# Routing tail of the grouped MoE: block-to-expert table computed one block per partition and spread by a matmul, with the round counts released ahead of it

A Trainium2 kernel in raw Bass, reviewed for correctness before it was run.

## The reference

~~~python
import math
import jax, jax.numpy as jnp
from jax import lax
import numpy as np
D_MODEL = 1024
BATCH = 1
SEQ = 512
DEPTH = 2
GRID_W = 64
GLA_HEADS = 4
GLA_DK = 64
GLA_DV = 128
GLA_RANK = 16
GLA_TAU = 16.0
GLA_CHUNK = 64
NA_HEADS = 8
NA_DH = 64
WIN_H = 8
WIN_W = 16
Q_BLOCK_W = 16
K_BLOCK_W = 32
N_EXPERTS = 32
N_GROUPS = 4
EXPERTS_PER_GROUP = N_EXPERTS // N_GROUPS
TOP_K = 2
D_EXPERT = 512
MOE_BLOCK = 128
GLA_QK_W = GLA_HEADS * GLA_DK
GLA_V_W = GLA_HEADS * GLA_DV
NA_W = NA_HEADS * NA_DH
MIX_W = GLA_V_W + NA_W
IN_W = 2 * GLA_QK_W + 2 * GLA_V_W + 2 * GLA_RANK + 3 * NA_W
EPS = 1e-6
NEG = -1e30
kernel_name = "hybrid_gla_natten_grouped_moe_encoder"
def _split_points():
    widths = [GLA_QK_W, GLA_QK_W, GLA_V_W, GLA_V_W, GLA_RANK, GLA_RANK, NA_W, NA_W, NA_W]
    pts, acc = [], 0
    for w in widths[:-1]:
        acc += w
        pts.append(acc)
    return pts
def rms_norm(x, g):
    xf = x.astype(jnp.float32)
    y = xf * lax.rsqrt(jnp.mean(xf * xf, axis=-1, keepdims=True) + EPS)
    return (y * g.astype(jnp.float32)).astype(x.dtype)
def _heads(t, n):
    b, s, _ = t.shape
    return t.reshape(b, s, n, -1).transpose(0, 2, 1, 3)
def gla_scan(q, k, v, log_a, strict):
    B, H, T, dk = q.shape
    dv = v.shape[-1]
    C = GLA_CHUNK
    nc = T // C
    def chunks(t):
        return jnp.moveaxis(t.reshape(B, H, nc, C, t.shape[-1]), 2, 0)
    qc, kc, vc, ac = chunks(q), chunks(k), chunks(v), chunks(log_a)
    bc = jnp.cumsum(ac, axis=-2)
    mask = jnp.tril(jnp.ones((C, C), dtype=bool), -1 if strict else 0)
    def step(S, inp):
        q_, k_, v_, b_ = inp
        diff = b_[:, :, :, None, :] - b_[:, :, None, :, :]
        decay = jnp.exp(jnp.where(mask[:, :, None], diff, -jnp.inf))
        scores = jnp.sum(q_[:, :, :, None, :] * k_[:, :, None, :, :] * decay, axis=-1)
        o = (jnp.einsum('bhij,bhje->bhie', scores, v_)
             + jnp.einsum('bhid,bhde->bhie', q_ * jnp.exp(b_), S))
        b_last = b_[:, :, -1:, :]
        S_new = (jnp.exp(b_last[:, :, 0, :])[..., None] * S
                 + jnp.einsum('bhjd,bhje->bhde', k_ * jnp.exp(b_last - b_), v_))
        return S_new, o
    S0 = jnp.zeros((B, H, dk, dv), jnp.float32)
    _, o = lax.scan(step, S0, (qc, kc, vc, bc))
    return jnp.moveaxis(o, 0, 2).reshape(B, H, T, dv)
def _na_indices(rows):
    kh = min(WIN_H, rows)
    r = np.arange(rows)
    row_start = np.clip(r - kh // 2, 0, rows - kh)
    key_rows = row_start[:, None] + np.arange(kh)
    n_cb = GRID_W // Q_BLOCK_W
    q_cols = np.arange(n_cb)[:, None] * Q_BLOCK_W + np.arange(Q_BLOCK_W)
    col_start = np.clip(q_cols - WIN_W // 2, 0, GRID_W - WIN_W)
    blk_start = np.clip(np.arange(n_cb) * Q_BLOCK_W - WIN_W // 2, 0, GRID_W - K_BLOCK_W)
    key_cols = blk_start[:, None] + np.arange(K_BLOCK_W)
    col_ok = ((key_cols[:, None, :] >= col_start[:, :, None])
              & (key_cols[:, None, :] < col_start[:, :, None] + WIN_W))
    L = kh * K_BLOCK_W
    tok = (key_rows[:, None, :, None] * GRID_W + key_cols[None, :, None, :]).reshape(rows, n_cb, L)
    mask = np.broadcast_to(col_ok[:, :, None, :], (n_cb, Q_BLOCK_W, kh, K_BLOCK_W)).reshape(n_cb, Q_BLOCK_W, L)
    rel_r = key_rows - r[:, None] + WIN_H - 1
    rel_c = np.clip(key_cols[:, None, :] - q_cols[:, :, None] + WIN_W - 1, 0, 2 * WIN_W - 2)
    full = (rows, n_cb, Q_BLOCK_W, kh, K_BLOCK_W)
    ri = np.broadcast_to(rel_r[:, None, None, :, None], full).reshape(rows, n_cb, Q_BLOCK_W, L)
    ci = np.broadcast_to(rel_c[None, :, :, None, :], full).reshape(rows, n_cb, Q_BLOCK_W, L)
    return tok, mask, ri, ci
def neighborhood_attention(q, k, v, rpb):
    B, H, T, dh = q.shape
    rows = T // GRID_W
    tok, mask, ri, ci = _na_indices(rows)
    n_cb = GRID_W // Q_BLOCK_W
    qb = q.reshape(B, H, rows, n_cb, Q_BLOCK_W, dh)
    kg = k[:, :, tok]
    vg = v[:, :, tok]
    s = jnp.einsum('bhrnqd,bhrnkd->bhrnqk', qb, kg).astype(jnp.float32) * (dh ** -0.5)
    bias = rpb.astype(jnp.float32)[:, ri, ci]
    s = jnp.where(mask[None, None, None], s + bias[None], NEG)
    p = jax.nn.softmax(s, axis=-1)
    o = jnp.einsum('bhrnqk,bhrnkd->bhrnqd', p.astype(v.dtype), vg)
    return o.reshape(B, H, T, dh)
def mixer(h, w_in, gate_w, gate_b, gla_norm, q_norm, k_norm, rpb, w_out):
    B, T, _ = h.shape
    f32 = jnp.float32
    proj = h @ w_in
    qg, kg, vg, gg, lf, lb, qn, kn, vn = jnp.split(proj, _split_points(), axis=-1)
    q = _heads(qg, GLA_HEADS).astype(f32) * (GLA_DK ** -0.5)
    k = _heads(kg, GLA_HEADS).astype(f32)
    v = _heads(vg, GLA_HEADS).astype(f32)
    la_f = _heads(jax.nn.log_sigmoid((lf @ gate_w[0] + gate_b[0]).astype(f32)) / GLA_TAU, GLA_HEADS)
    la_b = _heads(jax.nn.log_sigmoid((lb @ gate_w[1] + gate_b[1]).astype(f32)) / GLA_TAU, GLA_HEADS)
    o_f = gla_scan(q, k, v, la_f, False)
    flip = lambda t: jnp.flip(t, axis=2)
    o_b = flip(gla_scan(flip(q), flip(k), flip(v), flip(la_b), True))
    o_gla = rms_norm(o_f + o_b, gla_norm)
    o_gla = o_gla.transpose(0, 2, 1, 3).reshape(B, T, GLA_V_W) * jax.nn.silu(gg.astype(f32))
    qh = rms_norm(_heads(qn, NA_HEADS), q_norm)
    kh = rms_norm(_heads(kn, NA_HEADS), k_norm)
    vh = _heads(vn, NA_HEADS)
    o_na = neighborhood_attention(qh, kh, vh, rpb).transpose(0, 2, 1, 3).reshape(B, T, NA_W)
    cat = jnp.concatenate([o_gla.astype(h.dtype), o_na.astype(h.dtype)], axis=-1)
    return cat @ w_out
def grouped_moe(h, router_w, router_b, w1, w3, w2):
    N, D = h.shape
    f32 = jnp.float32
    scores = jax.nn.sigmoid(h.astype(f32) @ router_w.astype(f32))
    sel = scores + router_b.astype(f32)
    grp = sel.reshape(N, N_GROUPS, EXPERTS_PER_GROUP)
    group_score = lax.top_k(grp, TOP_K)[0].sum(-1)
    best = jnp.argmax(group_score, axis=-1)
    in_grp = jnp.take_along_axis(grp, best[:, None, None], axis=1)[:, 0]
    _, local = lax.top_k(in_grp, TOP_K)
    eidx = best[:, None] * EXPERTS_PER_GROUP + local
    gw = jnp.take_along_axis(scores, eidx, axis=1)
    gw = gw / jnp.sum(gw, axis=-1, keepdims=True)
    M = N * TOP_K
    flat_e = eidx.reshape(-1)
    flat_tok = jnp.repeat(jnp.arange(N, dtype=jnp.int32), TOP_K)
    order = jnp.argsort(flat_e)
    sorted_e = flat_e[order]
    sorted_tok = flat_tok[order]
    sorted_w = gw.reshape(-1)[order]
    counts = jnp.bincount(flat_e, length=N_EXPERTS)
    padded = (counts + MOE_BLOCK - 1) // MOE_BLOCK * MOE_BLOCK
    pad_end = jnp.cumsum(padded)
    pad_start = pad_end - padded
    start = jnp.cumsum(counts) - counts
    dest = pad_start[sorted_e] + (jnp.arange(M) - start[sorted_e])
    P = (-(-M // MOE_BLOCK) + N_EXPERTS) * MOE_BLOCK
    NB = P // MOE_BLOCK
    buf_tok = jnp.full((P,), N, jnp.int32).at[dest].set(sorted_tok)
    h_pad = jnp.concatenate([h, jnp.zeros((1, D), h.dtype)], axis=0)
    xb = h_pad[buf_tok].reshape(NB, MOE_BLOCK, D)
    blk_e = jnp.minimum(jnp.searchsorted(pad_end, jnp.arange(NB) * MOE_BLOCK, side='right'), N_EXPERTS - 1)
    def expert_block(args):
        xblk, e = args
        return (jax.nn.silu(xblk @ w1[e]) * (xblk @ w3[e])) @ w2[e]
    y = lax.map(expert_block, (xb, blk_e)).reshape(P, D)
    y_assign = y[dest].astype(f32) * sorted_w[:, None]
    out = jax.ops.segment_sum(y_assign, sorted_tok, num_segments=N)
    return out.astype(h.dtype)
def setup_inputs(seed: int = 0) -> dict:
    key = jax.random.key(seed)
    ks = jax.random.split(key, 20)
    nrm = lambda k, s: jax.random.normal(k, s, jnp.float32)
    D = D_MODEL
    return {
        "x": nrm(ks[0], (BATCH, SEQ, D)),
        "c": nrm(ks[1], (BATCH, D)),
        "w_ada": nrm(ks[2], (DEPTH, D, 6 * D)) * (0.5 * D ** -0.5),
        "b_ada": nrm(ks[3], (DEPTH, 6 * D)) * 0.02,
        "attn_norm": 1.0 + 0.05 * nrm(ks[4], (DEPTH, D)),
        "ffn_norm": 1.0 + 0.05 * nrm(ks[5], (DEPTH, D)),
        "w_in": nrm(ks[6], (DEPTH, D, IN_W)) * D ** -0.5,
        "gla_gate_w": nrm(ks[7], (DEPTH, 2, GLA_RANK, GLA_QK_W)) * GLA_RANK ** -0.5,
        "gla_gate_b": 0.1 * nrm(ks[8], (DEPTH, 2, GLA_QK_W)),
        "gla_out_norm": 1.0 + 0.05 * nrm(ks[9], (DEPTH, GLA_DV)),
        "na_q_norm": 1.0 + 0.05 * nrm(ks[10], (DEPTH, NA_DH)),
        "na_k_norm": 1.0 + 0.05 * nrm(ks[11], (DEPTH, NA_DH)),
        "na_rpb": 0.02 * nrm(ks[12], (DEPTH, NA_HEADS, 2 * WIN_H - 1, 2 * WIN_W - 1)),
        "w_out": nrm(ks[13], (DEPTH, MIX_W, D)) * MIX_W ** -0.5,
        "router_w": nrm(ks[14], (D, N_EXPERTS)) * D ** -0.5,
        "router_b": 0.01 * nrm(ks[15], (N_EXPERTS,)),
        "w1": nrm(ks[16], (DEPTH, N_EXPERTS, D, D_EXPERT)) * D ** -0.5,
        "w3": nrm(ks[17], (DEPTH, N_EXPERTS, D, D_EXPERT)) * D ** -0.5,
        "w2": nrm(ks[18], (DEPTH, N_EXPERTS, D_EXPERT, D)) * D_EXPERT ** -0.5,
    }
def reference(x, c, w_ada, b_ada, attn_norm, ffn_norm, w_in, gla_gate_w, gla_gate_b,
              gla_out_norm, na_q_norm, na_k_norm, na_rpb, w_out, router_w, router_b,
              w1, w3, w2):
    B, T, D = x.shape
    c_act = jax.nn.silu(c)
    for l in range(DEPTH):
        mod = c_act @ w_ada[l] + b_ada[l]
        sh1, sc1, g1, sh2, sc2, g2 = jnp.split(mod, 6, axis=-1)
        h = rms_norm(x, attn_norm[l]) * (1.0 + sc1[:, None]) + sh1[:, None]
        x = x + g1[:, None] * mixer(h, w_in[l], gla_gate_w[l], gla_gate_b[l], gla_out_norm[l],
                                    na_q_norm[l], na_k_norm[l], na_rpb[l], w_out[l])
        h = rms_norm(x, ffn_norm[l]) * (1.0 + sc2[:, None]) + sh2[:, None]
        y = grouped_moe(h.reshape(B * T, D), router_w, router_b, w1[l], w3[l], w2[l])
        x = x + g2[:, None] * y.reshape(B, T, D)
    return x
_drawn_inputs = setup_inputs
def setup_inputs(seed=0):
    import zlib
    import numpy as np
    out = dict(_drawn_inputs(seed))
    spreads = {}
    factors = {'na_q_norm': 8.0, 'na_k_norm': 4.388, 'na_rpb': 8.0}
    for name, (base, spread) in spreads.items():
        noise = np.random.default_rng([zlib.crc32(name.encode()), seed]).standard_normal(out[name].shape)
        drawn = base * np.exp(spread * noise) if base else spread * noise
        out[name] = __import__('jax').numpy.asarray(drawn.astype(out[name].dtype))
    for name, factor in factors.items():
        out[name] = (out[name] * factor).astype(out[name].dtype)
    return out
~~~

## The kernel before

This version passed the check below.

Parts that the change does not touch are left out, as marked.

~~~python
from contextlib import ExitStack
import concourse.bass as bass
from concourse import mybir
F32 = mybir.dt.float32
I32 = mybir.dt.int32
ALU = mybir.AluOpType
ACT = mybir.ActivationFunctionType
AX = mybir.AxisListType.X
P = 128
T = 512
D = 1024
L = 2
KD = D // P
TT = T // P
ROWS, COLS = 8, 64
NE, NG, EG = 32, 4, 8
DE = 512
SLOTS = 64
MAXOV = 2 * T // SLOTS
PAD_AT = 18
NBLK = NE + MAXOV
NONE = 4096
EPS = 1e-6
NEG = -1e30
TAU_INV = 1.0 / 16.0
C_QK, C_V, C_G, C_LF, C_QN, C_KN, C_VN = 0, 512, 1024, 1536, 1568, 2080, 2592
IN_W = 3104
RPB_W = 15 * 31
RPB_PAD = 16
KEY_AT = [0, 1, 3, 4]
RPB_OFF = [0, -8, -8, -16]
MASK_OF = [0, 1, 1, 2]
LEVELS = [6, 5, 4, 3, 2, 1, 0]
TAIL = [("y", 0, 0, 4), ("cv",), ("y", 1, 0, 4), ("x", 0), ("y", 2, 0, 2), ("lg", 0), ("x", 1), ("y", 2, 2, 4), ("lg", 1),
        ("y", 3, 0, 2), ("x", 2), ("y", 3, 2, 3), ("lg", 2), ("y", 3, 3, 4), ("x", 3), ("lg", 3)]
FILLERS = ("kn", "vf", "vt", "ada")
RING = 6
NPAR = 19
ADA_PIECES = 24
WIN_PIECES = 12
DVE_STEPS, ACT_STEPS = 275, 26
class Signal:
    def __init__(self, nc, ctx, name, per, first=0):
        self.s = ctx.enter_context(nc.semaphore(name))
# ... lines 45 to 48 left out
def tile_plan():
# ... lines 50 to 77 left out
    for d in range(5):
        if d < 4:
            t += [(("S", 2 * d + r, i), "d") for i in range(2) for r in range(2)]
        if d >= 1:
            t += [(("PT", 2 * d - 2 + r, i), "a") for r in range(2) for i in range(2)]
    for kind, *at in TAIL:
        if kind == "y":
            t += [(("y", m, at[0]), "d") for m in range(at[1], at[2])]
        elif kind == "x":
            t += [(("x", 2, at[0], h), "ad"[h]) for h in range(2)]
        else:
            t += [((kind, *at), "d")]
    t += [(("rank",), "d"), (("over",), "d"), (("slot",), "d"), (("slot2",), "d")]
    return t
def build(nc, A):
    plan = tile_plan()
    index = {key: n for n, (key, _) in enumerate(plan)}
    taken, seen = {}, {"a": 0, "d": 0}
    side = {("kn", i): 6 + i % 2 for i in range(4)}
    side[("rank",)] = 7
    in_ring = [key for key, _ in plan if key not in side]
    place = {key: n for n, key in enumerate(in_ring)}
    mean_of = {"kn": "kms", "qn": "qms", "o": "oms"}
    def taken_at(key):
        if key[0] in mean_of:
            return index[(mean_of[key[0]], key[1])] + 0.5
        if key[0] == "S" and key[1] % 2 and key[2] == 0:
            return index[("S", key[1] - 1, 1)] + 0.5
        return index[key]
    order = sorted(plan, key=lambda e: taken_at(e[0]))
    for key, who in order:
        seen[who] += 1
        taken[key] = (who, seen[who])
    with ExitStack() as ctx:
        def sb(name, shape, dt=F32):
            return ctx.enter_context(nc.sbuf_tensor(name, shape, dt))
# ... lines 114 to 123 left out
        brow = sb("brow", [P, 2, 256])
        ident = sb("ident", [P, P])
        ones = sb("ones", [P, P])
        mean64 = sb("mean64", [P, P])
        upto = sb("upto", [P, P])
# ... lines 129 to 143 left out
        rstd = sb("rstd", [P, 8])
        mx = sb("mx", [P, 2, 4])
        nmx = sb("nmx", [P, 2, 4])
        sm = sb("sm", [P, 2, 4])
        rsm = sb("rsm", [P, 2, 4])
        dec = sb("dec", [P, 4, TT])
        gwt = sb("gwt", [P, 2, TT])
        slot_tok = sb("slot_tok", [SLOTS, NBLK], I32)
        slot_row = sb("slot_row", [P, NBLK], I32)
        tok_now = sb("tok_now", [SLOTS, 3], I32)
        row_now = sb("row_now", [P, 3], I32)
        len_mul, len_add = sb("len_mul", [P, 4]), sb("len_add", [P, 4])
        half_row = sb("half_row", [P, 1])
        wneg = sb("wneg", [P, 3, 32])
        rounds = sb("rounds", [P, 3], I32)
        rounds_f = sb("rounds_f", [P, 1])
        one_c = sb("one_c", [P, 1])
        pad0 = pool_a[0:L, 0:RPB_PAD]
        fold = sb("fold", [P, 32])
        ctmp = sb("ctmp", [P, KD])
        qscale = sb("qscale", [P, 1])
        lo = sb("lo", [P, 4])
        tok8 = sb("tok8", [P, 8])
        flat = ring[:, :, :].rearrange("p s n -> p (s n)")
        win_w = [flat[:, i * 2048:(i + 1) * 2048].rearrange("p (k n) -> p k n", k=KD) for i in range(2)]
# ... lines 169 to 175 left out
        Z = 8192
# ... lines 177 to 225 left out
        w13 = [[w_home[u][i].rearrange("p (k n) -> p k n", k=KD) for i in range(2)] for u in range(3)]
        w2s = [w_home[u][2].rearrange("p (h q n) -> p h q n", h=2, q=2) for u in range(3)]
        def rt_at(a, n):
            return pool_a[:, 3072 + a:3072 + a + n]
        R = {name: rt_at(i * 128, 128) for i, name in enumerate(
            ("score", "sel", "oh1", "oh2", "tmp", "sel2", "first", "lin", "pick1", "pick2", "mask",
             "rank", "dst", "ge", "t2", "t3"))}
        small = [rt_at(2048 + i * 32, 32) for i in range(24)]
        oslot = rt_at(11 * P, 8 * SLOTS).rearrange("p (j n) -> p j n", j=8)
        picks_v = rt_at(8 * P, 2 * P)
        prod = rt_at(2 * P, 2 * P)
        oblk = rt_at(2864, 8 * NBLK).rearrange("p (j n) -> p j n", j=8)
        wide = rt_at(0, NBLK * NE).rearrange("p (b e) -> p b e", b=NBLK)
        blk_exp = pool_b[:, 4096:4096 + NBLK].bitcast(I32)
        blk_real = pool_b[:, 4144:4144 + NBLK].bitcast(I32)
        iota8 = sb("iota8", [P, EG])
        iota4 = iota8[:, EG - NG:EG]
        iota_s = sb("iota_s", [P, 64])
        io_p, io_f, xor, xsh = (pool_c[:, i * P:(i + 1) * P].bitcast(I32) for i in range(4))
        xfl = pool_c[:, 512:640]
        io_8, io_t = (pool_c[:, a:b].bitcast(I32) for a, b in ((640, 648), (648, 656)))
        bank = [ctx.enter_context(nc.psum_tensor(f"bank{i}", [P, 512], F32)) for i in range(8)]
        rpb_pad = nc.dram_tensor("rpb_padded", [L, 8 * RPB_W + 2 * RPB_PAD], F32).ap()
        xn_dram = nc.dram_tensor("xn_rows", [T, D], F32).ap()
        y_dram = nc.dram_tensor("y_rows", [2 * T, D], F32).ap()
# ... lines 251 to 282 left out
        lev_q, lev_k = sig("lev_q", 7), sig("lev_k", 7)
        sq_done, rt_done = sig("sq_done", 12), sig("rt_done", 12)
        cat_g = sig("cat_g", 1)
        bm_done = sig("bm_done", 8)
        smax_done, sexp_done = sig("smax_done", 8), sig("sexp_done", 8)
        prob_done = sig("prob_done", 8)
        on_done = sig("on_done", 4)
        cat_n = sig("cat_n", 4)
        x_mid = sig("x_mid", TT)
        mask_done, over_in, slot1h = sig("mask_done", 2), sig("over_in", 1), sig("slot1h", 1)
        cv_in = sig("cv_in", 1)
        slots_set = sig("slots_set", 1)
        routed = sig("routed", 1)
        blk = {n: sig(n, 0) for n in ("xg_T", "hg_done", "w1_used", "up_ready", "up_exp", "g_done", "gT_ready",
                                      "gTs_done", "y_ready", "y_evac", "y_free")}
        dve_blk = sig("dve_blk", 0)
        w_blk = [[sig(f"{n}_in{u}", 0) for n in ("w1", "w3", "w2")] for u in range(3)]
        gathered = [sig(f"gathered{u}", 0) for u in range(3)]
        tok_set = sig("tok_set", 0)
        y_stored = [sig(f"y_stored{u}", 0) for u in range(3)]
        row_set = sig("row_set", 0)
        yrows_in = [sig(f"yrows_in{tt}", 16) for tt in range(TT)]
        out_done = sig("out_done", 0)
        cstep, pstep = sig("cstep", 0), sig("pstep", 0)
        route_exp = sig("route_exp", 2)
        def bank_of(key):
            return bank[side[key] if key in side else place[key] % RING]
        def held_before(key):
            if key in side:
                return (key[0], key[1] - 2) if key[0] == "kn" and key[1] >= 2 else None
            return in_ring[place[key] - RING] if place[key] >= RING else None
        def ready(eng, l, key):
            eng.wait_ge(tile_ready.s, tile_ready.at(l, index[key] + 1))
# ... lines 316 to 320 left out
        def pass_on(eng):
            eng.sem_inc(passed[id(eng)].s, 1)
        def amat_of(n):
            m, half = n // 2, n % 2
            return amat[:, 2 * m:2 * m + 2, :, :].rearrange("p c (d r) i -> p c d r i", r=2)[:, :, :, half, :]
        def turns(t, back=0):
            return t + (4 - back)
        def free_bank(pe, l, key):
            held = held_before(key)
            if held is not None:
# ... lines 331 to 334 left out
        def reg_counts(eng):
            pass_on(eng)
            return (eng.value_load(rounds[0:1, 0:1], min_val=0, max_val=L * NBLK // 3),
                    eng.value_load(rounds[0:1, 1:2], min_val=NE // 3, max_val=NBLK // 3 - 1))
        wo_w = [ada_w[0], ada_w[1], win_w[0], win_w[1]]
        def ap_of(v, off, dims):
            return bass.AP(tensor=v.tensor, offset=v.offset + off, ap=[v.ap[0]] + dims)
        def rep(v, n):
            return bass.AP(tensor=v.tensor, offset=v.offset, ap=list(v.ap) + [[0, n]])
        def again(v, n):
            return bass.AP(tensor=v.tensor, offset=v.offset, ap=[v.ap[0], [0, n]] + list(v.ap[1:]))
        ada_cols = [2048 + 256 * m for m in range(16)] + [256 * m for m in range(8)]
# ... lines 347 to 358 left out
        def _(sp):
            def ada_piece(slot, layer, col):
                sp.dma_start(ada_w[slot], w_ada_v[layer][:, :, col:col + 256]).then_inc(ada_in[slot].s, 16)
                sp.dma_start(bias_row[slot][0:1, :], A["b_ada"].rearrange("l (a n) -> l a n", a=1)[layer][:, col:col + 256]
                             ).then_inc(ada_in[slot].s, 16)
            def load_w1(u, e):
                sp.dma_start(w_home[u][0], w1_v[e]).then_inc(w_blk[u][0].s, 16)
# ... lines 366 to 388 left out
            with sp.Fori(0, L) as l:
# ... lines 390 to 442 left out
                load_w2(2, l * NE + 2)
                sp.wait_ge(routed.s, routed.at(l, 1))
                rounds0, more = reg_counts(sp)
                middle = sp.value_load(rounds[0:1, 2:3], min_val=NE // 3 - 1, max_val=NBLK // 3 - 2)
# ... lines 447 to 492 left out
        def _(pe):
# ... lines 494 to 512 left out
            with pe.Fori(0, L) as l:
# ... lines 514 to 541 left out
                def ada_tile(n):
                    out = free_bank(pe, l, ("ada", n))
                    pe.wait_ge(ada_used.s, ada_used.at(l, 4 * (n + 1)))
                    if n in (0, 3):
                        mm(out[:, :], ones[:, :], acc[:, 0:512], True, True).then_inc(tile_ready.s, 1)
                        out = free_bank(pe, l, ("ada", n, 1))
                        mm(out[:, :], ones[:, :], acc[:, 512:1024], True, True).then_inc(tile_ready.s, 1)
                    else:
                        sum_chunk(out).then_inc(tile_ready.s, 1)
# ... lines 551 to 574 left out
                for c in range(TT):
                    out = free_bank(pe, l, ("z", c))
                    mm(out[:, :], lfx[:, c * P:(c + 1) * P], gatew[:, :], True, True).then_inc(tile_ready.s, 1)
                w = piece(3)
                for c in range(2):
# ... lines 580 to 590 left out
                for c in range(TT):
                    out = free_bank(pe, l, ("kx", c))
                    mm(out[:, 0:256], after[:, :], la[:, c, 0:256], True, True)
                    mm(out[:, 256:512], before[:, :], la[:, c, 256:512], True, True).then_inc(tile_ready.s, 1)
                    out = free_bank(pe, l, ("kt", c))
                    for d in range(2):
# ... lines 597 to 611 left out
                def mean_tile(key, n, weights):
                    out = free_bank(pe, l, key)
                    pe.wait_ge(sq_done.s, sq_done.at(l, n + 1))
                    mm(out[:, :], weights[:, :], sq[:, n % 2, :], True, True).then_inc(tile_ready.s, 1)
                def level_tiles(lev, kv, qv, mean_of=None):
                    for m in range(2):
# ... lines 618 to 711 left out
                def ranks(half):
# ... lines 713 to 715 left out
                    mm(out[:, at:at + 64], before[:, :], mask[:, at:at + 64], half == 0, half == 1)
                    mm(out[:, at + 32:at + 64], ones[:, :], mask[:, at:at + 32], False, True)
                    if half == 0:
                        mm(out[:, 64:128], ones[:, :], R["first"][:, 0:64], False, False)
                    for tt in (2 * half, 2 * half + 1):
                        last = mm(out[0:NE, 160:161], mask[:, tt * NE:(tt + 1) * NE], ones[:, 0:1], False, tt == TT - 1)
                    return last
                for kind, *at in TAIL:
# ... lines 724 to 727 left out
                    elif kind == "cv":
                        out = free_bank(pe, l, ("cv",))
                        pe.wait_ge(cv_in.s, cv_in.at(l, 1))
                        mm(out[:, 0:NE], ones[:, :], rwB_sum, True, True).then_inc(tile_ready.s, 1)
                    elif kind == "x":
                        norm_transposes(2, at[0])
                        if at[0] == TT - 1:
                            ranks(0)
                    else:
                        out = free_bank(pe, l, ("lg", at[0]))
                        hT_ready(2, at[0])
                        for k in range(KD):
# ... lines 740 to 742 left out
                ranks(1).then_inc(tile_ready.s, 1)
                out = free_bank(pe, l, ("over",))
                pe.wait_ge(over_in.s, over_in.at(l, 1))
                nov = R["t3"][0:NE, :]
                mm(out[:, 0:NE], nov, before[0:NE, 0:NE], True, True)
                mm(out[:, NE:NE + 1], nov, ones[0:NE, 0:1], True, True).then_inc(tile_ready.s, 1)
                out = free_bank(pe, l, ("slot",))
                pe.wait_ge(slot1h.s, slot1h.at(l, 1))
                for j in range(8):
                    last = mm(out[0:SLOTS, 0:NBLK], oslot[:, j, :], oblk[:, j, :], j == 0, j == 7)
                last.then_inc(tile_ready.s, 1)
                out = free_bank(pe, l, ("slot2",))
                for j in range(8):
                    last = mm(out[SLOTS:P, 0:NBLK], oslot[:, j, :], oblk[:, j, :], j == 0, j == 7)
                last.then_inc(tile_ready.s, 1)
                pe.wait_ge(routed.s, routed.at(l, 1))
                rounds0, more = reg_counts(pe)
                def turn(u, t, rnd):
                    pe.wait_ge(gathered[u].s, rnd * 16 + 16)
                    pe.wait_ge(blk["hg_done"].s, turns(t, 1))
                    pass_on(pe)
                    for k in range(KD):
                        src = xg[:, u, :].rearrange("p (n k) -> p k n", k=KD)[:, k, :]
                        last = nc.tensor.transpose(bank[0][:, k * SLOTS:(k + 1) * SLOTS], src,
                                                   ident[0:SLOTS, 0:SLOTS])
                    last.then_inc(blk["xg_T"].s, 1)
                def up(u, t, rnd):
                    pe.wait_ge(blk["hg_done"].s, turns(t))
                    pe.wait_ge(blk["g_done"].s, turns(t, 3))
                    for mat in range(2):
# ... lines 773 to 779 left out
                def turn_g(t):
                    pe.wait_ge(blk["g_done"].s, turns(t))
                    pe.wait_ge(blk["gTs_done"].s, turns(t, 1))
                    for q in range(2):
                        src = sil[:, 256:512].rearrange("p (n q) -> p q n", q=2)[:, q, :]
                        last = nc.tensor.transpose(bank[1][:, q * P:(q + 1) * P], src, ident[:, :])
                    last.then_inc(blk["gT_ready"].s, 1)
                def down(u, t, rnd):
# ... lines 788 to 819 left out
        def _(act):
# ... lines 821 to 825 left out
            F = nc.scalar.activation
# ... lines 827 to 841 left out
            with act.Fori(0, L) as l:
# ... lines 843 to 1022 left out
                        d = (h - 4) // 2
                        act.wait_ge(on_done.s, on_done.at(l, d + 1))
                        src = ap_of(bank[6 + d % 2][:, :], T - 1, [[-1, ROWS], [-ROWS, COLS]])
                        F(cat[:, 4 + d, :].rearrange("p (r c) -> p r c", c=COLS), src, ACT.Copy).then_inc(cat_n.s, 1)
                squares_of(2, 0), root_of(2, 0), take_x(0)
                squares_of(2, 1), root_of(2, 1), store_rows(0), take_x(1)
                squares_of(2, 2), root_of(2, 2), store_rows(1)
                score_exp(0)
                take_x(2), store_rows(2)
                squares_of(2, 3), take_x(3), root_of(2, 3)
                score_exp(1)
                store_rows(3)
                act.wait_ge(routed.s, routed.at(l, 1))
                rounds0, more = reg_counts(act)
                t0 = rounds0 * 3
                def up_exp(u, t):
                    act.wait_ge(blk["up_ready"].s, turns(t))
                    act.wait_ge(blk["g_done"].s, turns(t, 1))
                    F(sil[:, 0:256], bank[2 + u][:, 0:256], ACT.Exp, scale=-1.0).then_inc(blk["up_exp"].s, 1)
                def take(t):
                    act.wait_ge(blk["gT_ready"].s, turns(t))
                    act.wait_ge(blk["y_ready"].s, turns(t, 1))
                    F(gTs, bank[1][:, 0:256], ACT.Copy).then_inc(blk["gTs_done"].s, 1)
                up_exp(0, t0)
                with act.Fori(0, more) as i:
# ... lines 1048 to 1059 left out
        def _(dve):
            V = nc.vector
# ... lines 1062 to 1066 left out
            n0 = [0]
            def link0(ins):
                n0[0] += 1
                ins.then_inc(cstep.s, 1)
                dve.wait_ge(cstep.s, n0[0])
            V.memset(one_c[:, :], 1.0)
            V.memset(eps_c[:, :], EPS)
            link0(V.memset(brow[:, :, :].rearrange("p u n -> p (u n)"), 0.0))
            V.memset(pad0[:, :], 0.0).then_inc(consts_v.s, 1)
            V.memset(ones[:, :], 1.0)
            link0(V.memset(mean64[:, :], 0.0))
            V.memset(mean64[0:64, 0:64], 1.0 / 64)
            V.memset(mean64[64:128, 64:128], 1.0 / 64)
# ... lines 1080 to 1082 left out
            for n, (by, plus) in enumerate(((1.0, 13.0), (2.0, 23.0), (-3.0, -29.0), (3.0, 1.0))):
                V.memset(len_mul[:, n:n + 1], by)
                V.memset(len_add[:, n:n + 1], plus)
            V.memset(rounds[:, :], 0)
            V.memset(rounds_f[:, :], 0.0).then_inc(consts_v.s, 1)
            dve.wait_ge(c_act.s, 1)
            link0(V.tensor_scalar(ctmp[:, :], ctmp[:, :], 1.0, None, ALU.add))
            link0(V.reciprocal(ctmp[:, :], ctmp[:, :]))
            link0(V.tensor_tensor(ctmp[:, :], ctmp[:, :], c_sb[:, :], ALU.mult))
            V.tensor_copy(c_rep, rep(ctmp[:, :], 32)).then_inc(c_ready.s, 1)
            dve.wait_ge(consts_p.s, 1)
            link0(V.tensor_reduce(fold[:, :], ident[:, :].rearrange("p (j n) -> p n j", j=4), AX, ALU.add))
            link0(V.tensor_tensor(xor[:, :], io_p[:, :], io_f[:, :], ALU.bitwise_xor))
            for s_ in range(7):
                link0(V.tensor_scalar(xsh[:, :], xor[:, :], s_, None, ALU.arith_shift_right))
                link0(V.tensor_copy(xfl[:, :], xsh[:, :]))
                link0(V.tensor_scalar(lvl[:, s_, :], xfl[:, :], 1.0, None, ALU.is_equal))
            link0(V.tensor_scalar(xsh[:, 0:1], io_p[:, 0:1], 3, None, ALU.arith_shift_right))
            link0(V.tensor_copy(lo[:, 3:4], xsh[:, 0:1]))
            link0(V.tensor_scalar(lo[:, 1:2], lo[:, 3:4], -1.0, 15.0, ALU.mult, ALU.add))
            link0(V.tensor_scalar(lo[:, 0:1], lo[:, 1:2], -8.0, 0.0, ALU.add, ALU.max))
            link0(V.tensor_scalar(lo[:, 2:3], lo[:, 1:2], 8.0, 16.0, ALU.add, ALU.min))
            for m in range(3):
                link0(V.tensor_scalar(xfl[:, 0:32], iota_s[:, 0:32], lo[:, m:m + 1], None, ALU.subtract))
                link0(V.tensor_scalar(xfl[:, 32:64], xfl[:, 0:32], 0.0, None, ALU.is_ge))
                link0(V.tensor_scalar(xfl[:, 64:96], xfl[:, 0:32], 15.5, None, ALU.is_lt))
                link0(V.tensor_tensor(xfl[:, 96:128], xfl[:, 32:64], xfl[:, 64:96], ALU.mult))
                link0(V.tensor_scalar(wneg[:, m, :], xfl[:, 96:128], -1.0, -NEG, ALU.add, ALU.mult))
            for n in ("hg_done", "g_done"):
                dve.sem_inc(blk[n].s, 3)
            def ada_part(slot, quarter, k):
                out = acc[:, quarter * 256:(quarter + 1) * 256]
                return V.scalar_tensor_tensor(out=out, in0=ada_w[slot][:, k, :], scalar=ctmp[:, k:k + 1],
                                              in1=bias_row[slot] if k == 0 else out, op0=ALU.mult, op1=ALU.add)
            def ada_pieces(pieces, step):
                for k in range(KD):
                    for i, (slot, quarter) in enumerate(pieces):
                        ins = ada_part(slot, quarter, k)
                        if k == KD - 1:
                            ins.then_inc(ada_used.s, 1)
                        else:
                            step(ins, 0 if k == KD - 2 and i == len(pieces) - 1 else len(pieces) - 1)
            def own_column(b, out, step):
                tmp = acc[:, 0:256]
                step(V.tensor_tensor(tmp.rearrange("p (n k) -> p n k", k=KD), b.rearrange("p (n k) -> p n k", k=KD),
                                     rep(fold[:, :], KD), ALU.mult))
                return V.tensor_reduce(out, tmp.rearrange("p (n k) -> p k n", k=KD), AX, ALU.add)
            dve.wait_ge(start_bias_in.s, 32)
            dve.wait_ge(ada_used.s, 4)
            link0(own_column(bank[6][:, 0:256], B1[:, :], link0))
            link0(V.tensor_tensor(B1[:, :], B1[:, :], start_bias[:, 0, :], ALU.add))
            dve.wait_ge(ada_used.s, 8)
            link0(own_column(bank[7][:, 0:256], A1[:, :], link0))
            link0(V.tensor_tensor(A1[:, :], A1[:, :], start_bias[:, 1, :], ALU.add))
            V.scalar_tensor_tensor(out=A1[:, :], in0=A1[:, :], scalar=1.0, in1=anorm0[:, :],
                                   op0=ALU.add, op1=ALU.mult).then_inc(mod_ready.s, 1)
            with dve.Fori(0, L) as l:
# ... lines 1140 to 1396 left out
                step(V.tensor_tensor(rwB, rw_sb[:, :, :], rep(B2[:, :], NE), ALU.mult))
                V.tensor_reduce(rwB_sum, rwB.rearrange("p k n -> p n k"), AX, ALU.add).then_inc(cv_in.s, 1)
                for kind, *at in TAIL:
                    if kind == "y":
# ... lines 1401 to 1423 left out
                step(V.tensor_reduce(novT[0:NE, 0:1], c7[0:NE, 0:7], AX, ALU.add))
                V.tensor_scalar(t3[0:NE, :], ones[0:NE, :], novT[0:NE, 0:1], None, ALU.mult).then_inc(over_in.s, 1)
                def jte(a):
                    return a.rearrange("p (j e) -> p j e", e=NE)
# ... lines 1428 to 1431 left out
                V.tensor_tensor(prod.rearrange("p (j n) -> p j n", j=2), picks_v.rearrange("p (j n) -> p j n", j=2),
                                again(b[:, 0:128], 2), ALU.mult).then_inc(dve_took.s, 1)
                dve.wait_ge(dve_took.s, dve_took.at(l, taken[("rank",)][1]))
                step(V.tensor_reduce(place8, jte(prod), AX, ALU.add))
                step(V.tensor_copy(row_v, place8))
                step(V.tensor_scalar(nth_i, row_v, 6, None, ALU.arith_shift_right))
                step(V.tensor_copy(nth, nth_i))
                step(V.scalar_tensor_tensor(out=fb, in0=nth, scalar=-float(SLOTS), in1=place8, op0=ALU.mult, op1=ALU.add))
                step(V.tensor_scalar(after_first, nth, 1.0, None, ALU.min))
                V.tensor_tensor(late, jte(picks_v)[:, :, 0:3], rep(after_first, 3), ALU.mult)
                step(V.tensor_tensor(oslot, again(iota_s[:, :], 8), rep(fb, SLOTS), ALU.is_equal))
                b = tile(("over",))
                line, total = small[14], small[15]
                V.tensor_copy(total[:, 0:1], b[:, NE:NE + 1])
                step(V.tensor_copy(line, b[:, 0:NE]))
                dve.sem_inc(dve_took.s, 1)
                longer, lens = small[18], small[12][:, 0:4]
                V.tensor_tensor(line[:, 3:NE], line[:, 3:NE], iota_s[:, 0:NE - 3], ALU.add)
                step(V.tensor_scalar(longer[:, 0:5], thr[:, 8:13], total[:, 0:1], None, ALU.is_le))
                step(V.tensor_reduce(longer[:, 8:9], longer[:, 0:5], AX, ALU.add))
                V.tensor_tensor(late_by, line[:, 0:3], late_by, ALU.add)
                step(V.scalar_tensor_tensor(out=lens, in0=len_mul[:, :], scalar=longer[:, 8:9], in1=len_add[:, :],
                                            op0=ALU.mult, op1=ALU.add))
                step(V.tensor_tensor(lens[:, 3:4], lens[:, 3:4], total[:, 0:1], ALU.subtract))
                step(V.tensor_scalar(line[:, PAD_AT + 1:NE], line[:, PAD_AT + 1:NE], lens[:, 3:4], None, ALU.add))
                step(V.tensor_scalar(home[:, 3:NE], line[:, 3:NE], 3.0, None, ALU.add))
                V.tensor_tensor(late, late, again(late_by, 8), ALU.mult)
                step(V.tensor_tensor(jte(prod), jte(picks_v), again(home, 8), ALU.mult))
                step(V.tensor_tensor(jte(prod)[:, :, 0:3], jte(prod)[:, :, 0:3], late, ALU.add))
                fa = small[8][:, 0:8]
                step(V.tensor_reduce(fa, jte(prod), AX, ALU.add))
                step(V.tensor_tensor(fa, fa, nth, ALU.add))
                chain, past = small[10][:, 0:8], small[11][:, 0:8]
                step(V.tensor_scalar(chain, fa, lens[:, 0:1], None, ALU.is_ge))
                step(V.scalar_tensor_tensor(out=chain, in0=fa, scalar=lens[:, 1:2], in1=chain, op0=ALU.is_ge,
                                            op1=ALU.add))
                step(V.tensor_scalar(past, fa, -3.0, 0.0, ALU.add, ALU.max))
                step(V.scalar_tensor_tensor(out=past, in0=past, scalar=2.0, in1=fa, op0=ALU.mult, op1=ALU.add))
                step(V.scalar_tensor_tensor(out=fa, in0=chain, scalar=lens[:, 2:3], in1=past, op0=ALU.mult,
                                            op1=ALU.add))
                step(V.tensor_tensor(oblk, again(iota_s[:, 0:NBLK], 8), rep(fa, NBLK), ALU.is_equal))
                V.tensor_tensor(oblk, oblk, rep(tok8[:, :], NBLK), ALU.mult).then_inc(slot1h.s, 1)
                for j, pk in enumerate((pick1, pick2)):
                    step(V.tensor_tensor(tmp, pk, score, ALU.mult))
                    step(V.tensor_reduce(gwt[:, j, :], te(tmp), AX, ALU.add))
                wsum = small[7][:, 0:4]
                step(V.tensor_tensor(wsum, gwt[:, 0, :], gwt[:, 1, :], ALU.add))
                step(V.reciprocal(wsum, wsum))
                V.tensor_tensor(gwt[:, :, :], gwt[:, :, :], again(wsum, 2), ALU.mult)
                b = tile(("slot",))
                second = rt_at(2816, NBLK)
                step(V.tensor_scalar(second[0:SLOTS, :], b[0:SLOTS, 0:NBLK], float(T - NONE), -float(T), ALU.is_ge,
                                     ALU.mult))
                V.scalar_tensor_tensor(out=tok_now[:, :], in0=b[0:SLOTS, 0:3], scalar=float(NONE),
                                       in1=second[0:SLOTS, 0:3], op0=ALU.add, op1=ALU.add)
                V.scalar_tensor_tensor(out=slot_tok[:, :], in0=b[0:SLOTS, 0:NBLK], scalar=float(NONE),
                                       in1=second[0:SLOTS, :], op0=ALU.add, op1=ALU.add).then_inc(slots_set.s, 1)
                V.tensor_scalar(slot_row[0:SLOTS, :], b[0:SLOTS, 0:NBLK], 2.0, half_row[0:SLOTS, 0:1], ALU.mult, ALU.add
                                ).then_inc(dve_took.s, 1)
                b = tile(("slot2",))
                V.tensor_scalar(slot_row[SLOTS:P, :], b[SLOTS:P, 0:NBLK], 2.0, half_row[SLOTS:P, 0:1], ALU.mult, ALU.add
                                ).then_inc(dve_took.s, 1)
                dve.wait_ge(dve_took.s, dve_took.at(l, taken[("slot2",)][1]))
                place, ex = rt_at(NBLK * NE, NBLK), rt_at(NBLK * NE + NBLK, NBLK)
                step(V.tensor_scalar(total[:, 1:2], lens[:, 0:1], -3.0, None, ALU.add))
                by_chain = place.rearrange("p (n c) -> p c n", c=3)
                V.tensor_scalar(by_chain[:, 0, :], iota_s[:, 0:NBLK // 3], -1.0, None, ALU.add)
                for c in (1, 2):
                    step(V.tensor_scalar(by_chain[:, c, :], iota_s[:, 0:NBLK // 3], lens[:, c - 1:c], -4.0, ALU.add,
                                         ALU.add))
                step(V.tensor_tensor(wide, again(line, NBLK), rep(place, NE), ALU.is_le))
                step(V.tensor_reduce(ex, wide, AX, ALU.add))
                step(V.tensor_scalar(ex, ex, -1.0, None, ALU.add))
                step(V.tensor_copy(ex[:, 0:3], iota_s[:, 0:3]))
                V.tensor_copy(blk_exp, ex)
                V.tensor_tensor(blk_real[:, 3:NBLK], ex[:, 3:NBLK], ex[:, 0:NBLK - 3], ALU.not_equal)
                V.tensor_copy(rounds[:, 1:2], total[:, 1:2])
                V.tensor_scalar(rounds[:, 2:3], total[:, 1:2], -1.0, None, ALU.add)
                step(V.scalar_tensor_tensor(out=rounds_f[:, 0:1], in0=total[:, 1:2], scalar=1.0,
                                            in1=rounds_f[:, 0:1], op0=ALU.add, op1=ALU.add))
                dve.sem_inc(routed.s, 1)
                rounds0, more = reg_counts(dve)
                t0 = rounds0 * 3
                def own(ins, count):
                    ins.then_inc(dve_blk.s, 1)
                    dve.wait_ge(dve_blk.s, count)
                def modulate(t, count):
                    b = bank[0][:, :].rearrange("p (k s) -> p k s", k=KD)
                    dve.wait_ge(blk["xg_T"].s, turns(t))
                    dve.wait_ge(blk["up_ready"].s, turns(t, 1))
                    own(V.tensor_tensor(hgT, b, rep(A2[:, :], SLOTS), ALU.mult), count)
                    V.tensor_tensor(hgT, hgT, rep(B2[:, :], SLOTS), ALU.add).then_inc(blk["hg_done"].s, 1)
                def silu(u, t, count):
                    dve.wait_ge(blk["up_exp"].s, turns(t))
# ... lines 1526 to 1565 left out
        def _(pool):
            G_ = nc.gpsimd
            n0 = [0]
            def link0(ins):
                n0[0] += 1
                ins.then_inc(pstep.s, 1)
# ... lines 1572 to 1593 left out
            with pool.Fori(0, L) as l:
# ... lines 1595 to 1608 left out
                for h in range(8):
# ... lines 1610 to 1613 left out
                    for m in range(3):
                        src = ap_of(gtab[:, h, :], RPB_PAD - 8 * m, [[1, 32], [31, ROWS]])
                        last = G_.tensor_tensor(bm[h % 6][:, m, :].rearrange("p (c r) -> p c r", r=ROWS), src,
                                                rep(wneg[:, m, :], ROWS), ALU.add)
                    last.then_inc(bm_done.s, 1)
                pool.wait_ge(bm_done.s, bm_done.at(l, 8))
                pool.wait_ge(mask_done.s, mask_done.at(l, 1))
                pass_on(pool)
                rounds0 = pool.value_load(rounds[0:1, 0:1], min_val=0, max_val=L * NBLK // 3)
                t0 = rounds0 * 3
                def fetch(u):
# ... lines 1625 to 1641 left out
                def stored(u, rnd):
                    pool.wait_ge(y_stored[u].s, rnd * 16 + 16)
                    pool.sem_inc(blk["y_free"].s, 1)
                for u in range(3):
                    pool.wait_ge(blk["xg_T"].s, turns(t0 + u, 3))
                for i in range(2):
                    pool.wait_ge(xn_stored[i].s, xn_stored[i].at(l, 32))
                pool.wait_ge(slots_set.s, slots_set.at(l, 1))
                pass_on(pool)
                for u in range(3):
                    fetch(u)
                pool.sem_inc(tok_set.s, 3)
                pool.wait_ge(routed.s, routed.at(l, 1))
                pass_on(pool)
                more = pool.value_load(rounds[0:1, 1:2], min_val=NE // 3, max_val=NBLK // 3 - 1)
                G_.memset(pool_b[:, 4608:5120], 0.0).then_inc(bias_zero.s, 1)
                with pool.Fori(0, more) as i:
                    for u in range(3):
                        gather(u, i * 3 + (3 + u))
                        if u:
                            stored(u - 1, rounds0 + i)
                        scatter(u, i * 3 + u)
                    stored(2, rounds0 + i)
                for u in range(3):
                    scatter(u, more * 3 + u)
                    stored(u, rounds0 + more)
_INS = ["x", "c", "w_ada", "b_ada", "attn_norm", "ffn_norm", "w_in", "gla_gate_w", "gla_gate_b", "gla_out_norm",
        "na_q_norm", "na_k_norm", "na_rpb", "w_out", "router_w", "router_b", "w1", "w3", "w2"]
def kernel(**inputs):
# ... lines 1671 to 1675 left out
    for name in _INS:
        a = np.ascontiguousarray(inputs[name])
        arrays[name] = a
        aps[name] = nc.dram_tensor(name, a.shape, mybir.dt.from_np(a.dtype), kind="ExternalInput").ap()
    aps["out"] = nc.dram_tensor("out", (1, T, D), F32, kind="ExternalOutput").ap()
# ... lines 1681 to 1684 left out
~~~

## The change

The change replaces the wide compare of every block against every expert, 48 by 32 elements on each partition, by one 32-wide compare in which partition p stands for block p. A small matmul against the identity then lays the 48 counts out along the free axis on every partition. The round counts depend only on the chain length, so they are written and signalled earlier through `counted`. TensorE, ScalarE and GpSimd load their loop bounds then, while the sync engine still waits for the finished expert table.

~~~diff
--- before.py
+++ after.py
@@ -86,16 +86,16 @@
         elif kind == "x":
             t += [(("x", 2, at[0], h), "ad"[h]) for h in range(2)]
         else:
             t += [((kind, *at), "d")]
-    t += [(("rank",), "d"), (("over",), "d"), (("slot",), "d"), (("slot2",), "d")]
+    t += [(("rank",), "d"), (("over",), "d"), (("slot",), "d"), (("slot2",), "d"), (("experts",), "d")]
     return t
 def build(nc, A):
     plan = tile_plan()
     index = {key: n for n, (key, _) in enumerate(plan)}
     taken, seen = {}, {"a": 0, "d": 0}
     side = {("kn", i): 6 + i % 2 for i in range(4)}
-    side[("rank",)] = 7
+    side[("rank",)], side[("experts",)] = 7, 6
     in_ring = [key for key, _ in plan if key not in side]
     place = {key: n for n, key in enumerate(in_ring)}
     mean_of = {"kn": "kms", "qn": "qms", "o": "oms"}
     def taken_at(key):
@@ -152,8 +152,9 @@
         slot_row = sb("slot_row", [P, NBLK], I32)
         tok_now = sb("tok_now", [SLOTS, 3], I32)
         row_now = sb("row_now", [P, 3], I32)
         len_mul, len_add = sb("len_mul", [P, 4]), sb("len_add", [P, 4])
+        turn_c, turn_p = sb("turn_c", [P, 1]), sb("turn_p", [P, 1])
         half_row = sb("half_row", [P, 1])
         wneg = sb("wneg", [P, 3, 32])
         rounds = sb("rounds", [P, 3], I32)
         rounds_f = sb("rounds_f", [P, 1])
@@ -234,9 +235,9 @@
         oslot = rt_at(11 * P, 8 * SLOTS).rearrange("p (j n) -> p j n", j=8)
         picks_v = rt_at(8 * P, 2 * P)
         prod = rt_at(2 * P, 2 * P)
         oblk = rt_at(2864, 8 * NBLK).rearrange("p (j n) -> p j n", j=8)
-        wide = rt_at(0, NBLK * NE).rearrange("p (b e) -> p b e", b=NBLK)
+        expert_of = rt_at(15 * P, P)
         blk_exp = pool_b[:, 4096:4096 + NBLK].bitcast(I32)
         blk_real = pool_b[:, 4144:4144 + NBLK].bitcast(I32)
         iota8 = sb("iota8", [P, EG])
         iota4 = iota8[:, EG - NG:EG]
@@ -291,9 +292,9 @@
         x_mid = sig("x_mid", TT)
         mask_done, over_in, slot1h = sig("mask_done", 2), sig("over_in", 1), sig("slot1h", 1)
         cv_in = sig("cv_in", 1)
         slots_set = sig("slots_set", 1)
-        routed = sig("routed", 1)
+        routed, counted, experts_in = sig("routed", 1), sig("counted", 1), sig("experts_in", 1)
         blk = {n: sig(n, 0) for n in ("xg_T", "hg_done", "w1_used", "up_ready", "up_exp", "g_done", "gT_ready",
                                       "gTs_done", "y_ready", "y_evac", "y_free")}
         dve_blk = sig("dve_blk", 0)
         w_blk = [[sig(f"{n}_in{u}", 0) for n in ("w1", "w3", "w2")] for u in range(3)]
@@ -754,10 +755,13 @@
                 out = free_bank(pe, l, ("slot2",))
                 for j in range(8):
                     last = mm(out[SLOTS:P, 0:NBLK], oslot[:, j, :], oblk[:, j, :], j == 0, j == 7)
                 last.then_inc(tile_ready.s, 1)
-                pe.wait_ge(routed.s, routed.at(l, 1))
+                pe.wait_ge(counted.s, counted.at(l, 1))
                 rounds0, more = reg_counts(pe)
+                out = free_bank(pe, l, ("experts",))
+                pe.wait_ge(experts_in.s, experts_in.at(l, 1))
+                mm(out[:, 0:NBLK], expert_of[0:64, :], ident[0:64, 0:NBLK], True, True).then_inc(tile_ready.s, 1)
                 def turn(u, t, rnd):
                     pe.wait_ge(gathered[u].s, rnd * 16 + 16)
                     pe.wait_ge(blk["hg_done"].s, turns(t, 1))
                     pass_on(pe)
@@ -1031,9 +1035,9 @@
                 take_x(2), store_rows(2)
                 squares_of(2, 3), take_x(3), root_of(2, 3)
                 score_exp(1)
                 store_rows(3)
-                act.wait_ge(routed.s, routed.at(l, 1))
+                act.wait_ge(counted.s, counted.at(l, 1))
                 rounds0, more = reg_counts(act)
                 t0 = rounds0 * 3
                 def up_exp(u, t):
                     act.wait_ge(blk["up_ready"].s, turns(t))
@@ -1096,8 +1100,16 @@
             for s_ in range(7):
                 link0(V.tensor_scalar(xsh[:, :], xor[:, :], s_, None, ALU.arith_shift_right))
                 link0(V.tensor_copy(xfl[:, :], xsh[:, :]))
                 link0(V.tensor_scalar(lvl[:, s_, :], xfl[:, :], 1.0, None, ALU.is_equal))
+            link0(V.tensor_copy(xfl[:, 0:1], io_p[:, 0:1]))
+            link0(V.tensor_scalar(turn_c[:, :], xfl[:, 0:1], 43.0, None, ALU.mult))
+            link0(V.tensor_copy(xsh[:, 0:1], turn_c[:, :]))
+            link0(V.tensor_scalar(xsh[:, 0:1], xsh[:, 0:1], 7, None, ALU.arith_shift_right))
+            link0(V.tensor_copy(turn_p[:, :], xsh[:, 0:1]))
+            link0(V.scalar_tensor_tensor(out=turn_c[:, :], in0=turn_p[:, :], scalar=-3.0, in1=xfl[:, 0:1], op0=ALU.mult,
+                                         op1=ALU.add))
+            link0(V.tensor_scalar(turn_p[:, :], turn_p[:, :], -1.0, None, ALU.add))
             link0(V.tensor_scalar(xsh[:, 0:1], io_p[:, 0:1], 3, None, ALU.arith_shift_right))
             link0(V.tensor_copy(lo[:, 3:4], xsh[:, 0:1]))
             link0(V.tensor_scalar(lo[:, 1:2], lo[:, 3:4], -1.0, 15.0, ALU.mult, ALU.add))
             link0(V.tensor_scalar(lo[:, 0:1], lo[:, 1:2], -8.0, 0.0, ALU.add, ALU.max))
@@ -1470,8 +1482,14 @@
                 step(V.scalar_tensor_tensor(out=fa, in0=chain, scalar=lens[:, 2:3], in1=past, op0=ALU.mult,
                                             op1=ALU.add))
                 step(V.tensor_tensor(oblk, again(iota_s[:, 0:NBLK], 8), rep(fa, NBLK), ALU.is_equal))
                 V.tensor_tensor(oblk, oblk, rep(tok8[:, :], NBLK), ALU.mult).then_inc(slot1h.s, 1)
+                step(V.tensor_scalar(total[:, 1:2], lens[:, 0:1], -3.0, None, ALU.add))
+                V.tensor_copy(rounds[:, 1:2], total[:, 1:2])
+                V.tensor_scalar(rounds[:, 2:3], total[:, 1:2], -1.0, None, ALU.add)
+                step(V.scalar_tensor_tensor(out=rounds_f[:, 0:1], in0=total[:, 1:2], scalar=1.0,
+                                            in1=rounds_f[:, 0:1], op0=ALU.add, op1=ALU.add))
+                dve.sem_inc(counted.s, 1)
                 for j, pk in enumerate((pick1, pick2)):
                     step(V.tensor_tensor(tmp, pk, score, ALU.mult))
                     step(V.tensor_reduce(gwt[:, j, :], te(tmp), AX, ALU.add))
                 wsum = small[7][:, 0:4]
@@ -1491,25 +1509,21 @@
                 b = tile(("slot2",))
                 V.tensor_scalar(slot_row[SLOTS:P, :], b[SLOTS:P, 0:NBLK], 2.0, half_row[SLOTS:P, 0:1], ALU.mult, ALU.add
                                 ).then_inc(dve_took.s, 1)
                 dve.wait_ge(dve_took.s, dve_took.at(l, taken[("slot2",)][1]))
-                place, ex = rt_at(NBLK * NE, NBLK), rt_at(NBLK * NE + NBLK, NBLK)
-                step(V.tensor_scalar(total[:, 1:2], lens[:, 0:1], -3.0, None, ALU.add))
-                by_chain = place.rearrange("p (n c) -> p c n", c=3)
-                V.tensor_scalar(by_chain[:, 0, :], iota_s[:, 0:NBLK // 3], -1.0, None, ALU.add)
-                for c in (1, 2):
-                    step(V.tensor_scalar(by_chain[:, c, :], iota_s[:, 0:NBLK // 3], lens[:, c - 1:c], -4.0, ALU.add,
-                                         ALU.add))
-                step(V.tensor_tensor(wide, again(line, NBLK), rep(place, NE), ALU.is_le))
-                step(V.tensor_reduce(ex, wide, AX, ALU.add))
-                step(V.tensor_scalar(ex, ex, -1.0, None, ALU.add))
+                ex, at_or_under = rt_at(2 * P, NBLK), rt_at(3 * P, NE)
+                step(V.scalar_tensor_tensor(out=total[:, 2:3], in0=turn_c[:, :], scalar=total[:, 1:2], in1=turn_p[:, :],
+                                            op0=ALU.mult, op1=ALU.add))
+                step(V.tensor_scalar(at_or_under, line, total[:, 2:3], None, ALU.is_le))
+                step(V.tensor_reduce(total[:, 3:4], at_or_under, AX, ALU.add))
+                V.tensor_scalar(expert_of[0:64, :], ones[0:64, :], total[0:64, 3:4], None, ALU.mult
+                                ).then_inc(experts_in.s, 1)
+                b = tile(("experts",))
+                step(V.tensor_scalar(ex, b[:, 0:NBLK], -1.0, None, ALU.add))
+                dve.sem_inc(dve_took.s, 1)
                 step(V.tensor_copy(ex[:, 0:3], iota_s[:, 0:3]))
                 V.tensor_copy(blk_exp, ex)
-                V.tensor_tensor(blk_real[:, 3:NBLK], ex[:, 3:NBLK], ex[:, 0:NBLK - 3], ALU.not_equal)
-                V.tensor_copy(rounds[:, 1:2], total[:, 1:2])
-                V.tensor_scalar(rounds[:, 2:3], total[:, 1:2], -1.0, None, ALU.add)
-                step(V.scalar_tensor_tensor(out=rounds_f[:, 0:1], in0=total[:, 1:2], scalar=1.0,
-                                            in1=rounds_f[:, 0:1], op0=ALU.add, op1=ALU.add))
+                step(V.tensor_tensor(blk_real[:, 3:NBLK], ex[:, 3:NBLK], ex[:, 0:NBLK - 3], ALU.not_equal))
                 dve.sem_inc(routed.s, 1)
                 rounds0, more = reg_counts(dve)
                 t0 = rounds0 * 3
                 def own(ins, count):
@@ -1650,9 +1664,9 @@
                 pass_on(pool)
                 for u in range(3):
                     fetch(u)
                 pool.sem_inc(tok_set.s, 3)
-                pool.wait_ge(routed.s, routed.at(l, 1))
+                pool.wait_ge(counted.s, counted.at(l, 1))
                 pass_on(pool)
                 more = pool.value_load(rounds[0:1, 1:2], min_val=NE // 3, max_val=NBLK // 3 - 1)
                 G_.memset(pool_b[:, 4608:5120], 0.0).then_inc(bias_zero.s, 1)
                 with pool.Fori(0, more) as i:
~~~

## The check

The check is the build for the chip, then a run in the instruction-level simulator with its race detector on. The run must end, and the outputs must be finite and agree with the reference within bounds. The ways it can end:

A. it passes
B. a data race: two accesses to the same memory (SBUF, PSUM or DRAM) that nothing orders, a PSUM bank conflict among them
C. a semaphore race: a wait that different increments can meet, or an increment or clear that is not ordered with a wait and can change what the wait sees
D. deadlock or hang: instructions wait on each other for ever, whether the build finds the cycle, the simulator stops, or the run times out
E. NaN or inf turns up in an output or on the way
F. wrong values: finite, but they differ from the reference by more than the check allows
G. a read of memory that was never written or still holds another tile's data, or an access out of bounds
H. the build refuses the kernel: no space, an operand or instruction that the hardware rules do not allow, or a check of the builder such as low-precision accumulation
I. the chip stops the program with an error

## The review, before the run

**Release order (greatest risk).** PE, ACT and Pool now wait for `counted`, which DVE raises before it reads the `slot` and `slot2` tiles and before it writes `slot_tok` and `slot_row`.
- PE: before any expert work it also runs `pe.wait_ge(experts_in.s, experts_in.at(l, 1))`. DVE raises `experts_in` after waiting for its own `slot2` take. So `turn`, which overwrites `bank[0]`, cannot overtake DVE's reads of the ring banks.
- ACT: its first expert work is `up_exp`, which waits for `up_ready`. That needs `up` on PE, which needs `hg_done` from `modulate`, after `routed` on DVE.
- Pool: it already waits for `slots_set`, which DVE raises after `counted`. Compared with `routed`, it loses only DVE's later writes and PE's `slot2` matmul.
- The `memset` of `pool_b[:, 4608:5120]` touches none of those bytes; `blk_exp` and `blk_real` end at 4192.
- `slot_row` is the exposed buffer. The first `scatter` follows `gather(0, 3)`, which must see turn t0's `xg_T` before refilling `xg`. PE issues that turn after `experts_in`, so both halves of `slot_row` are ordered. The body of `gather` is not shown, so this place deserves the least trust.

**Bank 6.** `held_before(("experts",))` is None, so `free_bank` waits for nothing. The last users are the attention outputs in `bank[6 + d % 2]`, which ACT copies into `cat` with `cat_n`. The y tiles need all of `cat` before this point. `rank` relies on the same argument for bank 7. Any later writer in the expert loop sits behind `hg_done`, after DVE's stepped read of the experts tile.

**Counts.**
- The plan's last entry is also the last tile PE makes and the last DVE takes. `index` and `taken` are derived from the plan. The totals for `tile_ready` and `dve_took` are not shown and are presumably derived too.
- `DVE_STEPS` stays 275. Seven steps go: total, two `by_chain`, `wide`, its reduction, minus one, `rounds_f`. Seven come: total, `rounds_f`, `total[:, 2:3]`, `at_or_under`, its reduction, `ex`, `blk_real`.
- `counted` and `experts_in` each get one increment per layer, from DVE alone.
- No cycle: PE needs `experts_in`, and DVE gets there using only tiles PE has already issued.

**Completion.** `rounds[:, 1:2]` and `rounds[:, 2:3]` precede a stepped `rounds_f` on the same engine, then `dve.sem_inc(counted.s, 1)`. This is the earlier pattern moved up. `blk_exp` is likewise covered by the new step on `blk_real`.

**Arithmetic.**
- (43p)>>7 equals p//3 for p up to 127: the excess is p/384, and the worst case p=125 gives 0.326, below 1/3. So `turn_c` is p%3 and `turn_p` is p//3−1.
- The position is c(lens0−3)+n−1. For c=1 this is n+lens0−4, as before. For c=2 it is n+2·lens0−7. With lens0=longer+13 and lens1=2·longer+23, 2·lens0−3=lens1, so this is the old n+lens1−4.
- The trip count longer+10 stays within 10 to 15.

**Matmul.** `expert_of[0:64, :]` against `ident[0:64, 0:NBLK]` gives out[m, n] = the count of partition n. Rows 48 to 63 hold finite counts against zeros. Counts of at most 32 are exact.

**Memory.**
- `expert_of` is at rt 1920..2048, the old `t3`. `oslot` ends at 1920 and `small` begins at 2048. PE's read of `t3` as `nov` ended before DVE took the `over` tile.
- `ex` and `at_or_under` lie in the dead `prod`, which only DVE uses here.
- A 4096-wide weight home cannot fit into the gap around `t3` without hitting `small` or `oslot`, so the early weight loads do not touch it.
- `total[:, 2:4]` is written before it is read.
- Setup reads `io_p` before its existing later reads, and every operation is linked.

**Build.** There are two more one-column SBUF tensors and two more semaphores. SBUF looks tight, but this is a few bytes per partition. The shift and conversion forms already occur in the kernel.

A 0.87, B 0.05, C 0.01, D 0.02, E 0.005, F 0.02, G 0.01, H 0.014, I 0.001

Forecast: A

## The result

The version passed the check. It also gave the right result on a Trainium2 chip.

## An earlier try

An earlier version of this change failed with a data race:

~~~text
PsumBankConflict: PSUM bank conflict (core 0): PE WRITE(bank0) and the earlier DVE READ(bank0) both use PSUM bank 0, partitions 0-31, and nothing orders them: the earlier instruction is DVE instruction #676 and engine PE is only synchronized with DVE instructions through #675. Two engines may not access one 2048-byte PSUM bank within the same 32-partition quadrant at the same time, reads included and whether or not their bytes overlap (here partitions 0-127 on DVE and 0-127 on PE): the bank is one single-ported RAM per partition and the hardware does not arbitrate. On trn2 the NEFF runs to completion and NRT reports TRAINIUM_NC_ERROR_TYPE_PSUM_COLLISION (NRT_EXEC_COMPLETED_WITH_ERR, code 1004), a colliding read can return corrupted data and a colliding Activation or DVE write is mostly dropped; measured for every pairing of a PE write, an Activation read or write and a DVE read or write in one block, clean across quadrants and across banks. Order the two with a semaphore wait, or put them on different banks. (neuron-cc's scheduler fences such pairs, in a pass concourse does not run; Tile serializes the accesses to each PSUM bank.)
[cut]
~~~

From that version to this one:

~~~diff
--- before.py
+++ after.py
@@ -88,19 +88,19 @@
         else:
             t += [((kind, *at), "d")]
     t += [(("rank",), "d"), (("over",), "d"), (("slot",), "d"), (("slot2",), "d"), (("experts",), "d")]
     return t
 def build(nc, A):
     plan = tile_plan()
     index = {key: n for n, (key, _) in enumerate(plan)}
     taken, seen = {}, {"a": 0, "d": 0}
     side = {("kn", i): 6 + i % 2 for i in range(4)}
-    side[("rank",)] = 7
+    side[("rank",)], side[("experts",)] = 7, 6
     in_ring = [key for key, _ in plan if key not in side]
     place = {key: n for n, key in enumerate(in_ring)}
     mean_of = {"kn": "kms", "qn": "qms", "o": "oms"}
     def taken_at(key):
         if key[0] in mean_of:
             return index[(mean_of[key[0]], key[1])] + 0.5
         if key[0] == "S" and key[1] % 2 and key[2] == 0:
             return index[("S", key[1] - 1, 1)] + 0.5
         return index[key]
~~~

## Which parts matter

Each of these was run through the same check:

- the change without its part at lines 758 to 1035 (from `pe.wait_ge(routed.s, routed.at(l, 1))`) of the kernel before: deadlocked ("DeadlockException: Deadlock detected! / simulate(): machine quiescent with 6 timeline(s) still parked — deadlock: /   core 0 I-3158: parked on SemWait { wait: SyncWait { sync_type: semaphore, id: 173, ant_name: Some("routed"), wait_mode: sem_ge_reg, wait_value: None, wait_reg: Some("PE_tmp_2433") }, receive_overhead_ns: 12 }")
- the change without its part at lines 1100 to 1474 (from `link0(V.tensor_scalar(xsh[:, 0:1], io_p[:, 0:1], 3, None, ALU.arith_sh`) of the kernel before: was refused by the build ("AssertionError: [273] /   line 1681, in kernel: build(nc, aps) /   line 1063, in build: @block.vector")

## Why

**The new tile's bank (riskiest place).** DVE raises `experts_in` on the write of `expert_of` and reads the finished tile only afterwards, in `step(V.tensor_scalar(ex, b[:, 0:NBLK], -1.0, None, ALU.add))`. PE has nothing after its matmul that waits for that read before the first `turn`, which transposes into `bank[0]`.

`turn` waits for `turns(t, 1)`, which is t + 3. `hg_done` is primed with 3 and, by the shown waits, gains one per turn, so the first turn of a layer finds its count already met. Its other wait, `gathered`, appears to follow from `slots_set`, which also precedes the experts read (the body of `fetch` is left out). The old `routed` wait used to cover every ring read by DVE; the early release gives that up.

The fix is `side[("rank",)], side[("experts",)] = 7, 6`. The earlier try differed only there and left the tile in the six-bank ring. It failed with a PE write against a DVE read on bank 0, with PE ordered through DVE #675 and the read at #676. That fits the `expert_of` write followed at once by the `ex` read. The message does not name the two lines, and the ring position cannot be counted because plan lines are left out.

**The other ring reads.** DVE waits for its own take of `slot2` (`dve.wait_ge(dve_took.s, dve_took.at(l, taken[("slot2",)][1]))`) before it writes `expert_of`. PE's wait for `experts_in` therefore orders `turn` after the `slot` and `slot2` reads.

**Which signal PE waits for.** On PE the order is the `slot2` matmuls, the wait for `counted`, then the experts matmul. On DVE it is `counted`, the `slot2` reads, `experts_in`, the experts tile, then `routed`.

In the first run with a part left out, PE waited for `routed` after `slot2` and never made the experts tile. DVE comes to `b = tile(("experts",))` before `dve.sem_inc(routed.s, 1)`, so it waits for PE's tile while PE waits for `routed`. The report as printed shows one of six parked timelines, PE's wait on `routed`; no line for DVE is shown. Keeping the matmul but placing it behind a `routed` wait would close the same cycle (not run).

**Step count.** Seven stepped instructions go and seven come, so `DVE_STEPS` stays 275. The second run with a part left out dropped the setup of `turn_c` and `turn_p`, which is linked and not stepped, and the two stepped instructions of the `counted` block, and the build asserted with `[273]`, which is 275 − 2. The assertion itself is left out, but the number fits.

**Completion before the signals.** The Trainium skill's PSUM page says that an increment by the sequencer alone is no proof that earlier engine work has finished. Here `dve.sem_inc(counted.s, 1)` follows the stepped `rounds_f` write, and `dve.sem_inc(routed.s, 1)` follows the newly stepped `blk_real` write. Without that last step nothing at the end would hold `routed` back until the table is written (not run).

**Numbers.** 43p >> 7 equals p // 3 for p below 128. A factor of 42 would give 126 >> 7 = 0 for p = 3 (not run). Chain 1 gives n + lens0 − 4. Chain 2 gives n + 2·lens0 − 7, which equals n + lens1 − 4 because lens1 = 2·lens0 − 3. The matmul against `ident[0:64, 0:NBLK]` copies the count of partition n to column n on every partition.

**Not settled.** The order of ACT's last read of bank 6 before the experts write, and of the next bank 6 writer after the DVE read, rests partly on lines left out. The pass shows no conflict there. How `gather` and `scatter` order `slot_row` is also not visible in full.

## On a chip

The result states that this version also gave the right result on a Trainium2 chip, so its outputs in that run are not in question. The Trainium skill's PSUM page says that colliding reads near the edge of the overlap can return wrong data without an error, so a clean status would not prove the bank order, and neither would one correct run, whose timing may have kept the accesses apart; that rests on the waits in the code and on the race detector. Nothing shown says how much time the earlier release saves.

## The review in hindsight

The forecast was right. The deciding step was to go engine by engine through what each lost by waiting for `counted` instead of `routed`, and to find the replacement for PE: "DVE raises `experts_in` after waiting for its own `slot2` take". The seven-for-seven step count was also right, and the `[273]` of the second run fits it.

There is one gap. Of bank 6 the review says "Any later writer in the expert loop sits behind `hg_done`, after DVE's stepped read of the experts tile." Nothing shown contradicts that for bank 6, but the same argument does not carry over to `turn` on `bank[0]`. Its wait on `hg_done` is `turns(t, 1)`, t + 3, and the priming `dve.sem_inc(blk[n].s, 3)` lets the first turn through before this layer's `modulate`.

The statement is made and needed only for bank 6, so it is no error. But the review never said that the side bank is what keeps `turn` clear of the experts read. Working out the first turn's wait value would have shown that the same tile in ring bank 0 races, as the earlier try did.

## What to carry to other kernels

When a wait is moved to an earlier signal, list every read and write that the old signal covered, and every new one placed after the new signal, and find for each what still orders it with the next instruction on another engine that touches the same bank or bytes. Work a primed wait out with numbers for the first trip: a count that the priming already meets orders nothing that comes after the priming. A new tile in a rotating set of banks needs an order against the next phase's fixed use of those banks, or a bank outside them whose own earlier and later users are ordered with it. Before it makes a tile, a producer must not wait for a signal that its consumer raises only after taking that same tile.
